# Gate, projection and pool products of the mixer moved to token-major layout, with the pool scale loaded as a broadcast row

A Trainium2 kernel in Tile, reviewed for correctness before it was run.

## The reference

~~~python
import jax, jax.numpy as jnp
from jax import lax
import numpy as np
D_MODEL = 1024
BATCH = 1
SEQ = 256
DEPTH = 1
RMS_EPS = 1e-5
N_BRANCHES = 3
GMLP_WIDTH = D_MODEL
GMLP_HEADS = 8
GMLP_HEAD_DIM = GMLP_WIDTH // GMLP_HEADS
CHUNK = 128
POOL_WIDTH = D_MODEL
POOL_WINDOWS = (2, 4, 8, 16)
POOL_GROUPS = len(POOL_WINDOWS)
POOL_GROUP_DIM = POOL_WIDTH // POOL_GROUPS
CONV_WIDTH = D_MODEL
CONV_K = 3
SPLIT_POINTS = (
    GMLP_WIDTH,
    2 * GMLP_WIDTH,
    2 * GMLP_WIDTH + POOL_WIDTH,
    2 * GMLP_WIDTH + POOL_WIDTH + CONV_WIDTH,
    2 * GMLP_WIDTH + POOL_WIDTH + 2 * CONV_WIDTH,
    2 * GMLP_WIDTH + POOL_WIDTH + 3 * CONV_WIDTH,
)
IN_COLS = 2 * GMLP_WIDTH + POOL_WIDTH + 3 * CONV_WIDTH + N_BRANCHES * D_MODEL
N_EXPERTS = 32
TOP_K = 4
D_FF = D_MODEL
SWIGLU_LIMIT = 7.0
SWIGLU_ALPHA = 1.702
MOE_BLOCK = 128
kernel_name = "hybrid_gmlp_pool_conv_moe_adaln"
def rms_norm(x, g):
    xf = x.astype(jnp.float32)
    y = xf * lax.rsqrt(jnp.mean(xf * xf, axis=-1, keepdims=True) + RMS_EPS)
    return (y * g.astype(jnp.float32)).astype(x.dtype)
def gmlp_branch(u, v, norm_g, ws, bs, w_proj):
    bsz, seq, _ = v.shape
    u = jax.nn.gelu(u)
    v = rms_norm(jax.nn.gelu(v), norm_g)
    vb = v.reshape(bsz, seq // CHUNK, CHUNK, GMLP_HEADS, GMLP_HEAD_DIM)
    causal = jnp.tril(jnp.ones((CHUNK, CHUNK), dtype=bool))
    ws_m = jnp.where(causal[None], ws, jnp.zeros_like(ws))
    s = jnp.einsum('hts,bcshd->bcthd', ws_m, vb) + jnp.transpose(bs)[:, :, None]
    return (u * s.reshape(bsz, seq, GMLP_WIDTH)) @ w_proj
def pool_branch(p, pool_w, pool_scale):
    bsz, seq, _ = p.shape
    pf = p.astype(jnp.float32)
    cs = jnp.cumsum(pf, axis=1)
    pos = jnp.arange(seq)
    diffs = []
    for gi, w in enumerate(POOL_WINDOWS):
        sl = slice(gi * POOL_GROUP_DIM, (gi + 1) * POOL_GROUP_DIM)
        cs_g = cs[:, :, sl]
        lag = jnp.pad(cs_g, ((0, 0), (w, 0), (0, 0)))[:, :seq]
        cnt = jnp.minimum(pos + 1, w).astype(jnp.float32)[None, :, None]
        diffs.append((cs_g - lag) / cnt - pf[:, :, sl])
    d = jnp.stack(diffs, axis=2).astype(p.dtype)
    y = jnp.einsum('bsgc,gce->bsge', d, pool_w).reshape(bsz, seq, POOL_WIDTH)
    return y * pool_scale
def conv_branch(xc, b_gate, c_gate, conv_w, w_proj):
    z = c_gate * xc
    zp = jnp.pad(z, ((0, 0), (CONV_K - 1, 0), (0, 0)))
    seq = z.shape[1]
    conv = sum(conv_w[k] * zp[:, k:k + seq] for k in range(CONV_K))
    return (b_gate * conv) @ w_proj
def hybrid_mixer(h, w_in, gmlp_norm_g, gmlp_ws, gmlp_bs, w_proj_a, pool_w, pool_scale,
                 conv_w, w_proj_c, w_out):
    z = jnp.einsum('bsd,dn->bsn', h, w_in)
    u, v, p, xc, b_gate, c_gate, gates = jnp.split(z, SPLIT_POINTS, axis=-1)
    ya = gmlp_branch(u, v, gmlp_norm_g, gmlp_ws, gmlp_bs, w_proj_a)
    yb = pool_branch(p, pool_w, pool_scale)
    yc = conv_branch(xc, b_gate, c_gate, conv_w, w_proj_c)
    ga, gb, gc = jnp.split(jax.nn.sigmoid(gates), N_BRANCHES, axis=-1)
    return (ga * ya + gb * yb + gc * yc) @ w_out
def moe_ffn(h, router_w, router_b, w_gu, b_gu, w_down, b_down):
    bsz, seq, d = h.shape
    n_tok = bsz * seq
    n_assign = n_tok * TOP_K
    n_rows = n_assign + N_EXPERTS * MOE_BLOCK
    n_blocks = n_rows // MOE_BLOCK
    t = h.reshape(n_tok, d)
    logits = (t @ router_w + router_b).astype(jnp.float32)
    top_vals, top_idx = lax.top_k(logits, TOP_K)
    gate_w = jax.nn.softmax(top_vals, axis=-1)
    flat_e = top_idx.reshape(-1).astype(jnp.int32)
    flat_tok = jnp.repeat(jnp.arange(n_tok, dtype=jnp.int32), TOP_K)
    order = jnp.argsort(flat_e)
    sorted_e = flat_e[order]
    sorted_tok = flat_tok[order]
    w_sorted = gate_w.reshape(-1)[order].astype(h.dtype)
    counts = jnp.bincount(flat_e, length=N_EXPERTS).astype(jnp.int32)
    padded = ((counts + MOE_BLOCK - 1) // MOE_BLOCK) * MOE_BLOCK
    pad_end = jnp.cumsum(padded)
    pad_start = pad_end - padded
    grp_start = jnp.cumsum(counts) - counts
    rank = jnp.arange(n_assign, dtype=jnp.int32) - grp_start[sorted_e]
    dest = pad_start[sorted_e] + rank
    row_tok = jnp.zeros((n_rows,), jnp.int32).at[dest].set(sorted_tok)
    xs = t[row_tok].reshape(n_blocks, MOE_BLOCK, d)
    block_start = jnp.arange(n_blocks, dtype=jnp.int32) * MOE_BLOCK
    block_e = jnp.minimum(jnp.searchsorted(pad_end, block_start, side='right'), N_EXPERTS - 1)
    def expert_block(args):
        xb, e = args
        gu = xb @ w_gu[e] + b_gu[e]
        gate, up = jnp.split(gu, 2, axis=-1)
        gate = jnp.minimum(gate, SWIGLU_LIMIT)
        up = jnp.clip(up, -SWIGLU_LIMIT, SWIGLU_LIMIT)
        glu = gate * jax.nn.sigmoid(SWIGLU_ALPHA * gate)
        return ((up + 1.0) * glu) @ w_down[e] + b_down[e]
    ys = lax.map(expert_block, (xs, block_e)).reshape(n_rows, d)
    y_assign = ys[dest] * w_sorted[:, None]
    out = jax.ops.segment_sum(y_assign, sorted_tok, num_segments=n_tok)
    return out.reshape(bsz, seq, d)
def setup_inputs(seed: int = 0) -> dict:
    key = jax.random.key(seed)
    ks = jax.random.split(key, 24)
    f32 = jnp.float32
    L, D = DEPTH, D_MODEL
    def nrm(k, shape, s):
        return jax.random.normal(k, shape, f32) * s
    return {
        "x": nrm(ks[0], (BATCH, SEQ, D), 1.0),
        "c": nrm(ks[1], (BATCH, D), 1.0),
        "norm1_g": 1.0 + nrm(ks[2], (L, D), 0.05),
        "ada_w": nrm(ks[3], (L, D, 6 * D), 0.2 * D ** -0.5),
        "ada_b": nrm(ks[4], (L, 6 * D), 0.02),
        "w_in": nrm(ks[5], (L, D, IN_COLS), D ** -0.5),
        "gmlp_norm_g": 1.0 + nrm(ks[6], (L, GMLP_WIDTH), 0.05),
        "gmlp_ws": nrm(ks[7], (L, GMLP_HEADS, CHUNK, CHUNK), CHUNK ** -0.5),
        "gmlp_bs": 1.0 + nrm(ks[8], (L, GMLP_HEADS, CHUNK), 0.05),
        "w_proj_a": nrm(ks[9], (L, GMLP_WIDTH, D), GMLP_WIDTH ** -0.5),
        "pool_w": nrm(ks[10], (L, POOL_GROUPS, POOL_GROUP_DIM, POOL_GROUP_DIM), POOL_GROUP_DIM ** -0.5),
        "pool_scale": 1.0 + nrm(ks[11], (L, POOL_WIDTH), 0.05),
        "conv_w": nrm(ks[12], (L, CONV_K, CONV_WIDTH), CONV_K ** -0.5),
        "w_proj_c": nrm(ks[13], (L, CONV_WIDTH, D), CONV_WIDTH ** -0.5),
        "w_out": nrm(ks[14], (L, D, D), D ** -0.5),
        "norm2_g": 1.0 + nrm(ks[15], (L, D), 0.05),
        "router_w": nrm(ks[16], (L, D, N_EXPERTS), D ** -0.5),
        "router_b": nrm(ks[17], (L, N_EXPERTS), 0.01),
        "exp_w_gu": nrm(ks[18], (L, N_EXPERTS, D, 2 * D_FF), D ** -0.5),
        "exp_b_gu": nrm(ks[19], (L, N_EXPERTS, 2 * D_FF), 0.02),
        "exp_w_down": nrm(ks[20], (L, N_EXPERTS, D_FF, D), D_FF ** -0.5),
        "exp_b_down": nrm(ks[21], (L, N_EXPERTS, D), 0.02),
        "final_g": 1.0 + nrm(ks[22], (D,), 0.05),
    }
def reference(x, c, norm1_g, ada_w, ada_b, w_in, gmlp_norm_g, gmlp_ws, gmlp_bs, w_proj_a,
              pool_w, pool_scale, conv_w, w_proj_c, w_out, norm2_g, router_w, router_b,
              exp_w_gu, exp_b_gu, exp_w_down, exp_b_down, final_g):
    cond = jax.nn.silu(c)
    for l in range(DEPTH):
        mods = cond @ ada_w[l] + ada_b[l]
        sh1, sc1, g1, sh2, sc2, g2 = [m[:, None, :] for m in jnp.split(mods, 6, axis=-1)]
        h = rms_norm(x, norm1_g[l]) * (1.0 + sc1) + sh1
        x = x + g1 * hybrid_mixer(h, w_in[l], gmlp_norm_g[l], gmlp_ws[l], gmlp_bs[l], w_proj_a[l],
                                  pool_w[l], pool_scale[l], conv_w[l], w_proj_c[l], w_out[l])
        h = rms_norm(x, norm2_g[l]) * (1.0 + sc2) + sh2
        x = x + g2 * moe_ffn(h, router_w[l], router_b[l], exp_w_gu[l], exp_b_gu[l],
                             exp_w_down[l], exp_b_down[l])
    return rms_norm(x, final_g)
_drawn_inputs = setup_inputs
def setup_inputs(seed=0):
    import zlib
    import numpy as np
    out = dict(_drawn_inputs(seed))
    spreads = {}
    factors = {'norm1_g': 6.489,
     'gmlp_norm_g': 64.0,
     'gmlp_bs': 64.0,
     'pool_scale': 53.695,
     'norm2_g': 108.337,
     'router_b': 200.0,
     'exp_b_gu': 200.0,
     'exp_b_down': 200.0}
    for name, (base, spread) in spreads.items():
        noise = np.random.default_rng([zlib.crc32(name.encode()), seed]).standard_normal(out[name].shape)
        drawn = base * np.exp(spread * noise) if base else spread * noise
        out[name] = __import__('jax').numpy.asarray(drawn.astype(out[name].dtype))
    for name, factor in factors.items():
        out[name] = (out[name] * factor).astype(out[name].dtype)
    return out
~~~

## The kernel before

This version passed the check below.

Parts that the change does not touch are left out, as marked.

~~~python
from contextlib import ExitStack
import concourse.bass as bass
import concourse.tile as tile
from concourse import mybir
from concourse.masks import make_identity
from concourse._compat import with_exitstack
F32 = mybir.dt.float32
F32R = mybir.dt.float32r
BF16 = mybir.dt.bfloat16
I32 = mybir.dt.int32
U32 = mybir.dt.uint32
AF = mybir.ActivationFunctionType
OP = mybir.AluOpType
AX = mybir.AxisListType
PE = mybir.EngineType.PE
PSUM = bass.MemoryType.PSUM
P = 128
D = 1024
KB = D // P
T = 256
TT = T // P
FF = 1024
NE = 32
TOPK = 4
NP = NE // 2
HEADS = 8
EPS = 1e-5
FINE = 3
SPILL = 12
LIMIT = 7.0
ALPHA = 1.702
CHUNK_ELEMS = 4096
RING = 7
TA, TB = 3, 5
WARM = [8,0,4,0,2]
ON_PE = [4, 7, 8, 10]
ON_PE = {("ada1", q) for q in ON_PE if q < 4} | {("ada23", q - 4) for q in ON_PE if q >= 4}
ROOM = {'u': 1, 'gA': 1, 'pA': 1, 'p': 1, 'gB': 0.75, 'pw': 0.5, 'xc': 0.5, 'C': 1, 'B': 1, 'gC': 1, 'pC': 1, 'wo': 1}
WINDOWS = (2, 4, 8, 16)
PAD = 16
CAP_E = 64
GRP = 32
# ... lines 43 to 58 left out
def trunk(ctx: ExitStack, tc: tile.TileContext, x, c, norm1_g, ada_w, ada_b, w_in, gmlp_norm_g, gmlp_ws,
# ... lines 60 to 62 left out
    V, S, G, TE = nc.vector, nc.scalar, nc.gpsimd, nc.tensor
    keep = ctx.enter_context(tc.tile_pool(name="keep", bufs=1))
    ringp = ctx.enter_context(tc.tile_pool(name="ring", bufs=1))
    big = ctx.enter_context(tc.tile_pool(name="big", bufs=1))
    psa = ctx.enter_context(tc.tile_pool(name="psa", bufs=4, space=PSUM))
    psc = ctx.enter_context(tc.tile_pool(name="psc", bufs=2, space=PSUM))
    psb = ctx.enter_context(tc.tile_pool(name="psb", bufs=2, space=PSUM))
    ctx.enter_context(tc.manual_schedule())
    def vbank():
        return psa.tile([P, 512], F32, name="abank")
    def cbank():
        return psc.tile([P, 512], F32, name="cbank")
    def keep_clock(n, bank):
        if n == 0:
            return
# ... lines 78 to 80 left out
    turn6 = Turn([vbank] * 4 + [cbank] * 2)
    def abank():
        return turn6()()
    def bbank():
        return psb.tile([P, 512], F32, name="bbank")
    loads, got, place = [], [], []
    free_now = {}
    ring = ringp.tile([P, RING * CHUNK_ELEMS], F32, name="wchunk")
# ... lines 89 to 102 left out
    def issue(n):
        if not place:
            lay()
        while len(got) < len(loads):
# ... lines 107 to 113 left out
            else:
                if where not in free_now:
                    return
                t = free_now[where] or big.tile([P, CHUNK_ELEMS], F32, name=where)
# ... lines 118 to 120 left out
    held = set()
    def chunk(n):
        last[0] = max(n, last[0])
        issue(min(held | {last[0]}))
# ... lines 125 to 132 left out
    def load(dst, src):
        nc.sync.dma_start(dst, src)
    def blocks(t, k, n, off=0):
        return t[:, off:off + k * n].rearrange("p (k n) -> p k n", k=k)
    def rows_of(w, k0, k, c0, n):
# ... lines 138 to 142 left out
    Z = {n: i * D for i, n in enumerate(("u", "v", "p", "xc", "B", "C", "gA", "gB", "gC"))}
# ... lines 144 to 186 left out
    EXTRA = {(0, KB - 1): "rest", (1, KB - 2): "b2", (1, KB - 1): "b4"}
# ... lines 188 to 197 left out
    def add_gu(p, k):
        src = gu_rows(p, k // 2)[:, :, k % 2]
        def fn(t):
            c = 0
            for v in t if isinstance(t, list) else [t]:
                v = v.rearrange("p (e n) -> p e n", e=2)
                load(v, src[:, :, c:c + v.shape[2]])
                c += v.shape[2]
        gu_ids[p, k] = (add(fn, EXTRA.get((p, k))), None)
    def dn_rows(w, k0, k, c0, n):
        j, i = k0 // 4, k0 % 4
# ... lines 209 to 212 left out
    def add_dn(p, *slots):
# ... lines 214 to 221 left out
        for parts in slots:
# ... lines 223 to 225 left out
            for a in parts:
                dn_ids[p].append((i, off, a is parts[-1]) + a)
                off += 2 * a[1] * a[3]
    for p in range(NP):
# ... lines 230 to 246 left out
    xt = keep.tile([P, TT, D], F32, name="xt")
    ident = keep.tile([P, P], F32, name="ident")
    ones = keep.tile([P, P], F32, name="ones")
    vec1 = keep.tile([P, 32], F32, name="vec1")
    vec2 = keep.tile([P, 40], F32, name="vec2")
    vec3 = keep.tile([P, 24], F32, name="vec3")
    C_, N1, A1 = 0, 8, 16
    GG, PS_, CW = 0, 8, 16
    N2, A2 = 0, 8
    mod1 = keep.tile([P, 2, KB], F32, name="mod1")
    mod2 = keep.tile([P, 2 * KB], F32, name="mod2")
    a1 = keep.tile([P, KB], F32, name="a1")
    a2 = keep.tile([P, KB], F32, name="a2")
    rw = keep.tile([P, KB, NE], F32, name="rw")
    lgb = keep.tile([P, NE], F32, name="lgb")
    sh2 = mod2[:, :KB]
    idents = keep.tile([P, NE], F32, name="idents")
    cond = keep.tile([P, KB], F32, name="cond")
    firsts = keep.tile([P, 1], F32, name="firsts")
    nhalf = keep.tile([P, 2], F32, name="nhalf")
    st = keep.tile([P, 64], F32, name="st")
    invc = keep.tile([P, PAD], F32, name="invc")
    b4 = Carve(big.tile([P, CHUNK_ELEMS], F32, name="b4"))
    sigs = Turn([b4(T) for _ in range(8)])
    zp = [b4(PAD + T) for _ in range(2)]
    pads = Turn(zp)
    sums = Turn([b4(PAD + T) for _ in range(2)])
    hfs = Turn([b4(T) for _ in range(2)])
    vrow1, vrow2 = b4(P, rows=32), b4(P, rows=40)
    bsr = b4.t[:1, 8 * T:8 * T + D]
    wsr = big.tile([P, D], F32, name="row").rearrange("p (h s) -> p h s", h=HEADS)
    def vrows(dst, o, src):
        n = src.shape[0] // P
        load(dst[o:o + n], src.rearrange("(k p) -> k p", p=P))
    def late_loads():
        vrows(vrow2, GG, gmlp_norm_g[0])
        vrows(vrow2, PS_, pool_scale[0])
        load(vrow2[CW:CW + 24], conv_w[0].rearrange("w (k p) -> (w k) p", p=P))
        for o, v in ((N2, norm2_g[0]), (A2, ada_b[0, 3 * D:4 * D]), (A2 + KB, ada_b[0, 4 * D:5 * D])):
            load(vec3[:, o:o + KB].rearrange("p (j i) -> p j i", i=2), v.rearrange("(j p i) -> p j i", p=P, i=2))
        load(wsr, gmlp_ws[0].rearrange("h t s -> t h s"))
        load(bsr, gmlp_bs.rearrange("o h t -> o (h t)"))
        load(rw.rearrange("p (j i) e -> p j (i e)", i=2), router_w[0].rearrange("(j p i) e -> p j (i e)", p=P, i=2))
        load(lgb, router_b.to_broadcast([P, NE]))
    for tt in range(TT):
        load(xt[:, tt], x[0, tt * P:(tt + 1) * P, :])
    vrows(vrow1, C_, c[0])
    vrows(vrow1, N1, norm1_g[0])
    vrows(vrow1, A1, ada_b[0, :2 * D])
    V.memset(nhalf, -0.5)
    V.memset(ones, 1.0)
    make_identity(nc, ident)
    V.tensor_reduce(idents, ident.rearrange("p (g e) -> p e g", e=NE), AX.X, OP.add)
    V.tensor_reduce(firsts, ident.rearrange("p (g n) -> p n g", n=GRP)[:, 0], AX.X, OP.add)
    G.iota(invc, pattern=[[1, PAD]], base=1, channel_multiplier=0, allow_small_or_imprecise_dtypes=True)
    V.reciprocal(invc, invc)
    def rstd(r, m, w, table=False):
        t = st[:, 40:40 + w]
# ... lines 305 to 313 left out
    def mean_square(junk, in_, acc):
        S.activation(junk, in_, AF.Square, scale=D ** -0.5, accum_out=acc)
    issue(0)
    xn = big.tile([P, TT, D], F32, name="b3")
# ... lines 318 to 320 left out
    rstd(st[:, 10:12], st[:, 8:10], 2)
    pv = bbank()
    TE.transpose(pv[:, :32], vrow1, ident[:32, :32])
    S.activation(st[:, 0:8], pv[:, C_:C_ + 8], AF.Sigmoid)
    V.tensor_tensor(cond, pv[:, C_:C_ + 8], st[:, 0:8], op=OP.mult)
    keep_clock(WARM[0], bbank)
    for h in range(2):
        s = slice(h * 512, (h + 1) * 512)
        S.activation(xn[:, 0, s], xt[:, 0, s], AF.Copy, scale=st[:, 10:11])
        V.tensor_scalar(xn[:, 1, s], xt[:, 1, s], st[:, 11:12], None, op0=OP.mult)
    V.tensor_copy(vec1, pv[:, :32])
    table(AF.Gelu_apprx_tanh)
    xT = big.tile([P, KB, T], F32, name="b2")
    def turn_x(b):
        ph = vbank()
        for k in range(2):
            for tt in range(TT):
                kk = 2 * b + k
                TE.transpose(ph[:, k * T + tt * P:k * T + (tt + 1) * P], xn[:, tt, kk * P:(kk + 1) * P], ident)
        S.activation(xT[:, 2 * b:2 * b + 2], ph.rearrange("p (k t) -> p k t", k=2), AF.Copy)
    hp = big.tile([P, 2, KB, T], F32R, name="b1")
    hhi, hlo = hp[:, 0], hp[:, 1]
    def half(h):
        return slice(h * 512, (h + 1) * 512)
    def to_pair(hi, lo, full):
        S.activation(hi, full, AF.Copy)
        V.tensor_tensor(lo, full, hi.bitcast(F32), op=OP.subtract)
    def weigh_rows(acc, w, k, first=False):
        if first:
# ... lines 350 to 352 left out
    def weigh_tiles(ps, w, i):
        for g in range(4):
            k = 4 * i + g
            TE.matmul(ps[g * GRP:(g + 1) * GRP], lhsT=cond[:, k:k + 1].to_broadcast([P, GRP]), rhs=w[:, k], start=i == 0, stop=i == 1,
                      skip_group_check=True)
    def to_cols(acc, by):
        pc = bbank()
        for b in range(4):
            TE.matmul(pc[:, b:b + 1], lhsT=acc[:, b * P:(b + 1) * P], rhs=by[:, :1], start=True, stop=True)
        return pc[:, :4]
    def of_block(v, k):
        return v[:, 2 * (k // 2) * P:2 * (k // 2 + 1) * P].rearrange("p (q i) -> p i q", i=2)[:, k % 2]
    def to_sums(acc, by):
        ps = bbank()
        for b in range(4):
            TE.matmul(ps[b * GRP:(b + 1) * GRP, :P], lhsT=by[:, :1].to_broadcast([P, GRP]), rhs=of_block(acc, b), start=True, stop=True)
        t = acc[:, :P]
        S.activation(t, ps[:, :P], AF.Copy)
        return t
    def turn_sums(t):
        pc = bbank()
        TE.transpose(pc[:, :P], t, ident)
        return pc[:, 0:P:GRP]
    def ada1_rows(q):
        w = blocks(chunk(ids["ada1", q]), KB, 512)
        ps = bbank()
        for i in range(2):
            if q == 0:
# ... lines 381 to 383 left out
    def ada1_cols(q):
        pc = to_cols(blocks(got[ids["ada1", q]], KB, 512)[:, 0], firsts)
        held.discard(ids["ada1", q])
        ks = slice(2 * q, 2 * q + 2)
        V.tensor_tensor(mod1[:, :, ks], pc.rearrange("p (s b) -> p s b", s=2),
                        vec1[:, A1:A1 + 16].rearrange("p (s b) -> p s b", s=2)[:, :, ks], op=OP.add)
        V.scalar_tensor_tensor(a1[:, ks], mod1[:, 1, ks], 1.0, vec1[:, N1 + 2 * q:N1 + 2 * q + 2], op0=OP.add, op1=OP.mult)
    def h_block(kk):
        hf, sc, sh = hfs(), a1[:, kk:kk + 1], mod1[:, 0, kk:kk + 1]
        S.activation(hhi[:, kk], xT[:, kk], AF.Identity, scale=sc, bias=sh)
        V.tensor_scalar(hf, xT[:, kk], sc, sh, op0=OP.mult, op1=OP.add)
        V.tensor_tensor(hlo[:, kk], hf, hhi[:, kk].bitcast(F32), op=OP.subtract)
    steps = []
    def split(w, a):
        t = big.tile([P, 2, 512], F32R, name="spl", bufs=4)
        hi, lo = (t[:, i].rearrange("p (a b) -> p a b", a=a) for i in range(2))
        S.activation(hi, w, AF.Copy)
        V.tensor_tensor(lo, w, hi.bitcast(F32), op=OP.subtract)
        return hi, lo
    def pair3(out_, ws, xs_, first, last_):
        n = len(ws)
        for i, ((wh, wl), (xh, xl)) in enumerate(zip(ws, xs_)):
            TE.matmul(out_, lhsT=wh, rhs=xh, start=first and i == 0, stop=False)
            TE.matmul(out_, lhsT=wh, rhs=xl, start=False, stop=False)
        for i, ((wh, wl), (xh, xl)) in enumerate(zip(ws, xs_)):
            TE.matmul(out_, lhsT=wl, rhs=xh, start=False, stop=last_ and i == n - 1)
    def col_item(name, m, pair, evac):
        cell = {}
        def one(hf):
            def prep():
                w = blocks(chunk(ids[name, m // 4]), KB, 512)
                if (name, m % 4, hf) == ("p", 3, 1):
                    held.discard(ids[name, m // 4])
                cell[hf] = split(w[:, 4 * hf:4 * hf + 4, (m % 4) * P:(m % 4 + 1) * P], 4)
            def mm():
                if hf == 0:
                    cell["ps"] = abank()[:, :T]
                hi, lo = cell[hf]
                pair3(cell["ps"], [(hi[:, k], lo[:, k]) for k in range(4)],
                      [(pair[:, 0, 4 * hf + k], pair[:, 1, 4 * hf + k]) for k in range(4)], hf == 0, hf == 1)
            steps.append((prep, mm, (lambda: evac(m, cell["ps"])) if hf else None, name))
        for hf in range(2):
            one(hf)
    def row_step(get, kk, banks, pair, evac, before=None):
        cell = {}
        def prep():
            cell["w"] = split(get().unsqueeze(1), 1)
            if before:
                before()
        def mm():
            if kk == 0:
                banks.extend(vbank() for _ in range(TT))
            hi, lo = (a[:, 0] for a in cell["w"])
            for tt in range(TT):
                s = slice(tt * P, (tt + 1) * P)
                TE.matmul(banks[tt], lhsT=pair()[:, 0, kk, s], rhs=hi, start=kk == 0, stop=False)
                TE.matmul(banks[tt], lhsT=pair()[:, 1, kk, s], rhs=hi, start=False, stop=False)
            for tt in range(TT):
                s = slice(tt * P, (tt + 1) * P)
                TE.matmul(banks[tt], lhsT=pair()[:, 0, kk, s], rhs=lo, start=False, stop=kk == KB - 1)
        steps.append((prep, mm, evac, "v"))
    due = []
    def later(k, fn):
        due.append((at + k, fn))
    def other(fn, after=None):
        steps.append((None, fn, after, None))
    vcell = {}
    ap_ = {}
    def v_evac(h):
        if "t" not in vcell:
            vcell["t"] = big.tile([P, TT, D], F32, name="b3")
            ap_["a"] = big.tile([P, 2, KB, T], F32R, name="b2")
        s = half(h)
        def gelu(tt):
            S.activation(vcell["t"][:, tt, s], vcell[h][tt], AF.Gelu_apprx_tanh)
        def square(tt):
            o = 12 + 2 * h + tt
            mean_square(ap_["a"][:, 0, 4 * h + 2 * tt:4 * h + 2 * tt + 2], vcell["t"][:, tt, s].rearrange("p (a b) -> p a b", a=2),
                        st[:, o:o + 1])
        for tt in range(TT):
            later(tt, lambda tt=tt: gelu(tt))
            later(3 + tt, lambda tt=tt: square(tt))
    def v_norm():
        G.tensor_tensor(st[:, 12:14], st[:, 12:14], st[:, 14:16], op=OP.add)
        G.tensor_scalar(st[:, 12:14], st[:, 12:14], EPS, None, op0=OP.add)
        rstd(st[:, 14:16], st[:, 12:14], 2)
    def v_scale():
        vt = vcell["t"]
        S.activation(vt[:, 0], vt[:, 0], AF.Copy, scale=st[:, 14:15])
        V.tensor_scalar(vt[:, 1], vt[:, 1], st[:, 15:16], None, op0=OP.mult)
    vcell[0], vcell[1] = [], []
    walls = []
    us = {}
    def u_item(h, m):
        cell = {}
        def prep():
            w = blocks(chunk(ids["u", h]), 4, D)
            if m == KB - 1:
                held.discard(ids["u", h])
            cell["w"] = split(w[:, :, m * P:(m + 1) * P], 4)
        def mm():
            cell["ps"] = ps = (abank if h else cbank)()[:, :T]
            hi, lo = cell["w"]
            pair3(ps, [(hi[:, k], lo[:, k]) for k in range(4)], [(hhi[:, 4 * h + k], hlo[:, 4 * h + k]) for k in range(4)], True, True)
        def evac():
            if h == 0:
                us[m] = sigs()
                S.activation(us[m], cell["ps"], AF.Copy)
                return
            V.tensor_tensor(us[m], cell["ps"], us[m], op=OP.add)
            later(2, lambda: S.activation(us[m], us[m], AF.Gelu_apprx_tanh))
            if m == 4:
                v_norm()
            if m == 6:
                v_scale()
        steps.append((prep, mm, evac, "u"))
    sp = {}
    def spatial_setup():
        ps = {}
        def turn(b):
            ps[b] = bbank()
            for h in range(4):
                TE.transpose(ps[b][:, h * P:(h + 1) * P], wsr[:, 4 * b + h], ident)
        def turned(b):
            if b == 0:
                sp["w"] = big.tile([P, HEADS, P], F32, name="x4", bufs=2)
# ... lines 510 to 513 left out
        def bias(b):
            ps[b] = bbank()
            TE.matmul(ps[b], lhsT=ones[0:1], rhs=bsr[0:1, b * 512:(b + 1) * 512], start=True, stop=True)
        def biased(b):
            if b == 0:
                sp["b"] = big.tile([P, HEADS, P], F32, name="x4", bufs=2)
            V.tensor_copy(sp["b"][:, 4 * b:4 * b + 4], ps[b].rearrange("p (h t) -> p h t", h=4))
        def vectors():
            ps[2] = bbank()
            TE.transpose(ps[2][:, :40], vrow2, ident[:40, :40])
        def to_vec2():
            V.tensor_copy(vec2, ps[2][:, :40])
            for z in zp:
                G.memset(z[:, :PAD], 0.0)
# ... lines 528 to 554 left out
    v_steps(3)
    def spatial(m):
        vt, wsT = vcell["t"], sp["w"]
        ps = sp[m] = bbank()
        for tt in range(TT):
            TE.matmul(ps[:, tt * P:(tt + 1) * P], lhsT=vt[:, tt, m * P:(m + 1) * P], rhs=wsT[:, m],
                      start=True, stop=True)
    def gate_u(m):
        bsb, ps = sp["b"], sp[m]
        s = hfs()
# ... lines 565 to 569 left out
    class Act:
        def __getitem__(self, k):
            return ap_["a"][k]
    apair = Act()
    setup = spatial_setup()
    for m in range(KB):
        u_item(1, m)
        for s in setup[m:m + 1]:
            other(*s)
        if m == KB - 1:
            other(lambda: spatial(0), lambda: gate_u(0))
    spread = []
    rows = {}
    def ada23(j):
        n = ids["ada23", j]
        w = blocks(chunk(n), KB, 512)
        cell = {}
        if 2 <= j < 6:
            acc = w[:, 0]
# ... lines 589 to 591 left out
        if pe:
            def tiles():
                ps = bbank()
                for i in range(2):
                    weigh_tiles(ps, w, i)
                if 2 <= j < 6:
                    S.activation(acc, ps, AF.Copy)
                else:
                    V.tensor_tensor(acc, ps, acc, op=OP.add)
            spread.append((1, tiles))
        for k in range(0 if pe else KB):
            spread.append((1, lambda k=k: weigh_rows(acc, w[:, k], k, k == 0 and 2 <= j < 6)))
        def cols():
            cell["t"] = to_sums(acc, firsts if pe else ones)
        def turn_cols():
            cell["pc"] = turn_sums(cell["t"])
            held.discard(n)
        def cols_evac():
            u = 4 * (j - 2)
            V.tensor_tensor(mod2[:, u:u + 4], cell["pc"], vec3[:, A2 + u:A2 + u + 4], op=OP.add)
            if j == 3:
                ps = cell["pl"] = bbank()[:, :NE]
                for k in range(KB):
                    TE.matmul(ps, lhsT=sh2[:, k:k + 1].to_broadcast([P, P]), rhs=rw[:, k], start=k == 0, stop=k == KB - 1)
                V.tensor_tensor(lgb, ps, lgb, op=OP.add)
            if j == 5:
                V.scalar_tensor_tensor(a2, mod2[:, KB:], 1.0, vec3[:, N2:N2 + 8], op0=OP.add, op1=OP.mult)
                V.tensor_tensor(rw, rw, a2.unsqueeze(2).to_broadcast([P, KB, NE]), op=OP.mult)
        def weighed():
            if 2 <= j < 6:
                later(4, cols)
                later(6, turn_cols)
                later(8, cols_evac)
                return
            held.discard(n)
            if j == 1:
                later(4, gate1_rows)
        spread.append((0, weighed))
    def gate1_rows():
        sp["g1"] = big.tile([P, D], F32, name="x4", bufs=2)
        to_rows(0, sp["g1"])
    def gate_bias(j):
        if j % 2 == 0:
            rows["t"] = big.tile([P, D], F32, name="row")
        rows[j] = r = rows["t"][:, half(j % 2)]
        G.memset(r, 0.0)
        S.dma_start(r[0:1], ada_b[:, 2 * D + j * 512:2 * D + (j + 1) * 512])
    def to_rows(j, out_):
        for h in range(2):
            row_out(out_, h, row_product(j, h, bbank))
    def row_out(out_, h, pb):
        S.activation(out_[:, half(h)], pb, AF.Copy)
    def row_product(j, h, bank):
        pb = bank()
        by = firsts.to_broadcast([P, P]) if ("ada23", j + h) in ON_PE else ones
        TE.matmul(pb, lhsT=by, rhs=rows[j + h], start=True, stop=True)
        return pb
    mix = {}
    sig = {}
    def sig_evac(m, ps):
        sig[m] = sigs()
        S.activation(sig[m], ps, AF.Sigmoid)
    def pa_evac(m, ps):
        if "t" not in mix:
            mix["t"] = big.tile([P, KB, T], F32, name="b3")
        V.tensor_tensor(mix["t"][:, m], ps, sig[m], op=OP.mult)
    def p_evac(m, ps):
        w = WINDOWS[m // 2]
        pp = pads()
        S.activation(pp[:, PAD:], ps, AF.Copy)
        s, lag = pp, 1
        while lag < w:
            n = sums()
            lo = 2 * lag - 1
            V.tensor_tensor(n[:, lo:], s[:, lo:], s[:, lo - lag:PAD + T - lag], op=OP.add)
            s, lag = n, 2 * lag
        d = hfs()
        V.scalar_tensor_tensor(d, s[:, PAD:], 1.0 / w, pp[:, PAD:], op0=OP.mult, op1=OP.subtract)
        V.tensor_tensor(d[:, :w - 1], s[:, PAD:PAD + w - 1], invc[:, :w - 1], op=OP.mult)
        V.tensor_tensor(d[:, :w - 1], d[:, :w - 1], pp[:, PAD:PAD + w - 1], op=OP.subtract)
        later(2, lambda: to_pair(ap_["a"][:, 0, m], ap_["a"][:, 1, m], d))
    def pool_item(g):
        cell = {}
        def prep():
            n = ids["pw", g // 2]
            cell["w"] = split(blocks(chunk(n), 2, T, off=512 * (g % 2)), 2)
            if g % 2:
                held.discard(n)
        def mm(e):
            hi, lo = cell["w"]
            cell[e] = abank()[:, :T]
            pair3(cell[e], [(hi[:, k, e * P:(e + 1) * P], lo[:, k, e * P:(e + 1) * P]) for k in range(2)],
                  [(apair[:, 0, 2 * g + k], apair[:, 1, 2 * g + k]) for k in range(2)], True, True)
        def evac(e):
            m = 2 * g + e
            V.scalar_tensor_tensor(sig[m], cell[e], vec2[:, PS_ + m:PS_ + m + 1], sig[m], op0=OP.mult, op1=OP.mult)
            V.tensor_tensor(mix["t"][:, m], mix["t"][:, m], sig[m], op=OP.add)
        for e in range(2):
            steps.append((prep if e == 0 else None, lambda e=e: mm(e), lambda e=e: evac(e), "pw"))
    cv = {}
    def xc_evac(m, ps):
        cv[m] = sigs()
        S.activation(cv[m], ps, AF.Copy)
    def c_evac(m, ps):
        z = pads()
        V.tensor_tensor(z[:, PAD:], ps, cv[m], op=OP.mult)
        S.activation(cv[m], z[:, PAD - 2:PAD - 2 + T], AF.Copy, scale=vec2[:, CW + m:CW + m + 1])
        for i in (1, 2):
            V.scalar_tensor_tensor(cv[m], z[:, PAD - 2 + i:PAD - 2 + i + T], vec2[:, CW + 8 * i + m:CW + 8 * i + m + 1],
                                   cv[m], op0=OP.mult, op1=OP.add)
    def b_evac(m, ps):
        V.tensor_tensor(cv[m], ps, cv[m], op=OP.mult)
        to_pair(ap_["a"][:, 0, m], ap_["a"][:, 1, m], cv[m])
    fin = {}
    def pc_evac(m, ps):
        if "p" not in fin:
            fin["p"] = big.tile([P, 2, KB, T], F32R, name="b1")
        V.tensor_tensor(sig[m], ps, sig[m], op=OP.mult)
        V.tensor_tensor(sig[m], mix["t"][:, m], sig[m], op=OP.add)
        to_pair(fin["p"][:, 0, m], fin["p"][:, 1, m], sig[m])
    PIECES = ((0, 512), (512, 256), (768, 256))
    x1T = {}
    wo_banks = [[] for _ in PIECES]
    wtt = {}
    def wo_evac(i):
        c0, n = PIECES[i]
        s = slice(c0, c0 + n)
        for tt in range(TT):
            V.tensor_tensor(wtt["t"][:, tt, :n], wo_banks[i][tt][:, :n], sp["g1"][:, s], op=OP.mult)
        for tt in range(TT):
            V.tensor_tensor(xt[:, tt, s], xt[:, tt, s], wtt["t"][:, tt, :n], op=OP.add)
    def wo_square(i):
        c0, n = PIECES[i]
        for tt in range(TT):
            o = 48 + 2 * i + tt
            mean_square(wtt["t"][:, tt, :n], xt[:, tt, c0:c0 + n], st[:, o:o + 1])
    def turn_x1(k):
        if k == 0:
            x1T["t"] = big.tile([P, KB, T], F32, name="b3")
        a = bbank()
        x1T[k] = ps = (a[:, :T], bbank()[:, :T] if k == 6 else a[:, T:])
        for tt in range(TT):
            for j in range(2):
                TE.transpose(ps[j][:, tt * P:(tt + 1) * P], of_block(xt[:, tt], k + j), ident)
    def turned_x1(k):
        V.tensor_copy(x1T["t"][:, k], x1T[k][0])
# ... lines 738 to 743 left out
    def first_logits():
        x1T["l"] = abank()[:, :T]
        for k in range(4):
            TE.matmul(x1T["l"][k * NE:(k + 1) * NE], lhsT=rw[:, k], rhs=x1T["t"][:, k], start=True, stop=True)
    def first_logits_out():
        ps, x1T["l"] = x1T["l"], wtt["t"][:, 0, 256:]
        S.activation(x1T["l"], ps, AF.Copy)
    def add_first_logits():
        pl.extend(abank()[:, :NE] for _ in range(TT))
        for tt in range(TT):
            TE.matmul(pl[tt], lhsT=x1T["l"][:, tt * P:(tt + 1) * P], rhs=idents, start=True, stop=False)
    def wo_step(i, q):
        c0, n = PIECES[i]
        nk = 512 // n
        cell = {}
        def prep():
            w = blocks(chunk(ids["wo", c0 // 512]), KB, 512)
            cell["w"] = split(w[:, q * nk:(q + 1) * nk, c0 % 512:c0 % 512 + n], nk)
        def mm():
            if q == 0:
                wo_banks[i].extend(abank() for _ in range(TT))
            hi, lo = cell["w"]
            for tt in range(TT):
                s, o = slice(tt * P, (tt + 1) * P), wo_banks[i][tt][:, :n]
                for j in range(nk):
                    kk = q * nk + j
                    for x, w in ((0, hi), (1, hi), (0, lo)):
                        TE.matmul(o, lhsT=fin["p"][:, x, kk, s], rhs=w[:, j], start=kk == 0 and w is hi and x == 0,
                                  stop=kk == KB - 1 and w is lo)
        steps.append((prep, mm, (lambda: wo_evac(i)) if q == KB // nk - 1 else None, "wo"))
    def after_pc():
        table(AF.Abs_reciprocal_sqrt)
        release("b2")
        wtt["t"] = big.tile([P, 2, 512], F32, name="x4", bufs=2)
    cols = {"gA": (hp, sig_evac), "pA": (apair, pa_evac), "p": (hp, p_evac), "gB": (hp, sig_evac), "xc": (hp, xc_evac),
            "C": (hp, c_evac), "B": (hp, b_evac), "gC": (hp, sig_evac), "pC": (apair, pc_evac)}
    nada = 0
    for o in order:
        if o == "ada":
            if nada in (0, 6):
                other(lambda n=nada: (gate_bias(n), gate_bias(n + 1)))
            other(lambda n=nada: ada23(n))
            nada += 1
            continue
        name, h = o
        if name == "pw":
            continue
        if name == "wo":
            if h == 0:
                other(after_pc)
                for q in range(8):
                    wo_step(0, q)
                    if q == 0:
                        other(lambda: release("b4"))
            else:
                for i in (1, 2):
                    for q in range(4):
                        wo_step(i, q)
                        if (i, q) == (1, 0):
                            other(lambda: wo_square(0))
                        if (i, q) in ((1, 2), (1, 3)):
                            other(lambda k=2 * q - 4: turn_x1(k), lambda k=2 * q - 4: turned_x1(k))
                        if (i, q) == (2, 0):
                            other(lambda: wo_square(1))
                        if (i, q) == (2, 2):
                            other(lambda: turn_x1(4), lambda: turned_x1(4))
                            other(first_logits, first_logits_out)
        elif name == "p":
            for i, m in enumerate((0, 2, 1, 3)):
                col_item("p", 4 * h + m, hp, p_evac)
                col_item("gB", 4 * h + i, hp, sig_evac)
        else:
            pair, ev = cols[name]
            for m in range(4 * h, 4 * h + 4):
                if name == "gB":
                    continue
                if (name, h) == ("xc", 0):
                    pool_item(m)
                col_item(name, m, pair, ev)
                if name == "gA" and m < KB - 1:
                    other(lambda i=m + 1: spatial(i), lambda i=m + 1: gate_u(i))
    AHEAD = 3
    n = len(steps)
    done = live = at = room = 0
    for i in range(n + 1):
        while done < n and live <= AHEAD and not any(i <= c and done >= b for c, b in walls):
            if steps[done][0]:
                steps[done][0]()
                live += 1
            done += 1
        if i < n:
            steps[i][1]()
            live -= bool(steps[i][0])
            at = i
            room += ROOM.get(steps[i][3], 0)
            room = min(room, 1.5)
            while spread and room >= spread[0][0]:
                c, f = spread.pop(0)
                room -= c
                f()
        at = i
        for f in [f for k, f in due if k <= i]:
            f()
        due[:] = [(k, f) for k, f in due if k > i]
        if i and steps[i - 1][2]:
            steps[i - 1][2]()
    pk = Carve(big.tile([P, D], F32, name="x4", bufs=2))
    pk2 = Carve(big.tile([P, D], F32, name="spl", bufs=4))
    bgu = big.tile([P, D], F32, name="spl", bufs=4)
    bgp = big.tile([P, D], F32R, name="spl", bufs=4)
    ohs = pk2(2 * TT * P).rearrange("p (i n) -> p i n", i=2)
    iota32 = pk(NE)
    G.iota(iota32, pattern=[[1, NE]], base=0, channel_multiplier=0, allow_small_or_imprecise_dtypes=True)
    iota1 = pk(P)
    G.iota(iota1, pattern=[[1, P]], base=1, channel_multiplier=0, allow_small_or_imprecise_dtypes=True)
    before = pk(P // 2).bitcast(BF16)
    G.affine_select(before, ones, pattern=[[1, P]], compare_op=OP.is_gt, fill=0.0, base=0, channel_multiplier=-1)
    ones_b = pk(P // 2).bitcast(BF16)
    V.tensor_copy(ones_b, ones)
    wo_square(2)
    sq_ = st[:, 48:54].rearrange("p (i t) -> p i t", t=TT)
    G.tensor_tensor(st[:, 54:56], sq_[:, 0], sq_[:, 1], op=OP.add)
    keep_clock(WARM[4], abank)
    g2 = [row_product(6, 0, abank)]
    turn_x1(6)
    V.scalar_tensor_tensor(st[:, 54:56], sq_[:, 2], EPS, st[:, 54:56], op0=OP.add, op1=OP.add)
    turned_x1(6)
    r2 = st[:, 56:58]
    rstd(r2, st[:, 54:56], 2, True)
    add_first_logits()
    logits(4, KB)
    g2.append(row_product(6, 1, abank))
    def by_tt(ap):
        return ap.rearrange("p (t e) -> p t e", t=TT)
# ... lines 878 to 880 left out
    xn_xs = big.tile([P, 2, TT, D], F32, name="b1")
    xn2 = xn_xs[:, 0]
    for h in range(2):
        for tt in range(TT):
            S.activation(xn2[:, tt, half(h)].rearrange("p (j i q) -> p j i q", j=2, i=2),
                         xt[:, tt, half(h)].rearrange("p (j q i) -> p j i q", j=2, i=2), AF.Copy, scale=r2[:, tt:tt + 1])
    for g in range(4):
        S.dma_start(bgu[g * GRP:(g + 1) * GRP], exp_b_gu[0][:, g // 2 * D:(g // 2 + 1) * D])
    xs = [x1T["t"][:, 4 * i:4 * i + 4].rearrange("p k t -> p (k t)").rearrange("p (k n) -> p k n", k=KB) for i in range(2)]
    def scale_shift(k, out_, in_):
        if k % 2:
            S.activation(out_, in_, AF.Identity, scale=a2[:, k:k + 1], bias=sh2[:, k:k + 1])
        else:
            V.tensor_scalar(out_, in_, a2[:, k:k + 1], sh2[:, k:k + 1], op0=OP.mult, op1=OP.add)
# ... lines 895 to 910 left out
    wk = {"g2b": big.tile([P, D], F32, name="x4", bufs=2)}
# ... lines 912 to 954 left out
    rest = [xn_xs[:, 1].rearrange("p t d -> p (t d)")] + [big.tile([P, D], F32, name=n, bufs=b) for n, b in (("spl", 4), ("row", 1))]
# ... lines 956 to 961 left out
    def more_work_tiles():
        b = Carve(big.tile([P, CHUNK_ELEMS], F32, name="b4"))
# ... lines 964 to 974 left out
    ex = keep.tile([P, P], F32R, name="ex")
# ... lines 976 to 1018 left out
    rest_of_routing = [lambda: one_hot(1), bias_pair, expert_of_group, softmax, weights, overflow]
    def add_rows(ps, tt, s, gate=False):
        if gate:
            t = wk["su"]()
# ... lines 1023 to 1081 left out
    def in_turn(p):
        return sorted(range(KB), key=lambda k: (p, k) in EXTRA)
    def add_bias(pg, tiled=True):
        for b in range(4):
            s = slice(2 * GRP * (b // 2), 2 * GRP * (b // 2 + 1))
# ... lines 1087 to 1129 left out
    def spill(e, blk, pg, wt_, act, xe):
# ... lines 1131 to 1170 left out
        scatter(wt)
    def spills(*bufs):
        pg = [abank() for _ in range(4)]
        most = nc.values_load(ovi[0:1, NE:NE + 1], min_val=0, max_val=T, skip_runtime_bounds_check_because=why)
# ... lines 1175 to 1193 left out
    for p in range(1, NP):
# ... lines 1195 to 1218 left out
        if p == SPILL:
            tail = Carve(big.tile([P, CHUNK_ELEMS], F32, name="b2"))
# ... lines 1221 to 1263 left out
_INS = ["x", "c", "norm1_g", "ada_w", "ada_b", "w_in", "gmlp_norm_g", "gmlp_ws", "gmlp_bs", "w_proj_a", "pool_w",
        "pool_scale", "conv_w", "w_proj_c", "w_out", "norm2_g", "router_w", "router_b", "exp_w_gu", "exp_b_gu",
        "exp_w_down", "exp_b_down", "final_g"]
def kernel(**inputs):
# ... lines 1268 to 1272 left out
    for name in _INS:
        a = _np.ascontiguousarray(inputs[name])
        arrays[f"in_{name}_dram"] = a
        args.append(nc.dram_tensor(f"in_{name}_dram", a.shape, mybir.dt.from_np(a.dtype), kind="ExternalInput").ap())
    args.append(nc.dram_tensor("out_0_dram", (1, T, D), F32, kind="ExternalOutput").ap())
# ... lines 1278 to 1282 left out
~~~

## The change

The change computes gA, pA, gB, gC, pC and the pool products with tokens on the partitions, in full 512-column banks, so that each half needs two wide evacuations where four narrow ones stood before. The gates share one fixed `sig` view of `b4`, and `mix["t"]` takes the same layout. The pool scale now varies along the free axis, so it is loaded as a broadcast row into an `x4` tile. The final sum is transposed back by `turn_sum` into the hi/lo pair that the output projection reads.

~~~diff
--- before.py
+++ after.py
@@ -279,9 +279,8 @@
         n = src.shape[0] // P
         load(dst[o:o + n], src.rearrange("(k p) -> k p", p=P))
     def late_loads():
         vrows(vrow2, GG, gmlp_norm_g[0])
-        vrows(vrow2, PS_, pool_scale[0])
         load(vrow2[CW:CW + 24], conv_w[0].rearrange("w (k p) -> (w k) p", p=P))
         for o, v in ((N2, norm2_g[0]), (A2, ada_b[0, 3 * D:4 * D]), (A2 + KB, ada_b[0, 4 * D:5 * D])):
             load(vec3[:, o:o + KB].rearrange("p (j i) -> p j i", i=2), v.rearrange("(j p i) -> p j i", p=P, i=2))
         load(wsr, gmlp_ws[0].rearrange("h t s -> t h s"))
@@ -423,26 +422,32 @@
                       [(pair[:, 0, 4 * hf + k], pair[:, 1, 4 * hf + k]) for k in range(4)], hf == 0, hf == 1)
             steps.append((prep, mm, (lambda: evac(m, cell["ps"])) if hf else None, name))
         for hf in range(2):
             one(hf)
-    def row_step(get, kk, banks, pair, evac, before=None):
+    def row_step(get, kk, banks, pair, evac, before=None, bank=vbank, name="v"):
         cell = {}
         def prep():
             cell["w"] = split(get().unsqueeze(1), 1)
             if before:
                 before()
         def mm():
             if kk == 0:
-                banks.extend(vbank() for _ in range(TT))
+                banks.extend(bank() for _ in range(TT))
             hi, lo = (a[:, 0] for a in cell["w"])
             for tt in range(TT):
                 s = slice(tt * P, (tt + 1) * P)
                 TE.matmul(banks[tt], lhsT=pair()[:, 0, kk, s], rhs=hi, start=kk == 0, stop=False)
                 TE.matmul(banks[tt], lhsT=pair()[:, 1, kk, s], rhs=hi, start=False, stop=False)
             for tt in range(TT):
                 s = slice(tt * P, (tt + 1) * P)
                 TE.matmul(banks[tt], lhsT=pair()[:, 0, kk, s], rhs=lo, start=False, stop=kk == KB - 1)
-        steps.append((prep, mm, evac, "v"))
+        steps.append((prep, mm, evac, name))
+    def row_item(name, h, pair, evac):
+        banks = []
+        def add_step(kk):
+            row_step(lambda: blocks(chunk(ids[name, h]), KB, 512)[:, kk], kk, banks, lambda: pair,
+                     (lambda: evac(h, banks)) if kk == KB - 1 else None, None, abank, name)
+        return [lambda kk=kk: add_step(kk) for kk in range(KB)]
     due = []
     def later(k, fn):
         due.append((at + k, fn))
     def other(fn, after=None):
@@ -646,16 +651,19 @@
         by = firsts.to_broadcast([P, P]) if ("ada23", j + h) in ON_PE else ones
         TE.matmul(pb, lhsT=by, rhs=rows[j + h], start=True, stop=True)
         return pb
     mix = {}
-    sig = {}
-    def sig_evac(m, ps):
-        sig[m] = sigs()
-        S.activation(sig[m], ps, AF.Sigmoid)
-    def pa_evac(m, ps):
+    sig = b4.t[:, :8 * T].rearrange("p (h t n) -> p h t n", h=2, t=TT)
+    def sig_evac(h, ps):
+        for tt in range(TT):
+            S.activation(sig[:, h, tt], ps[tt], AF.Sigmoid)
+    def pa_evac(h, ps):
         if "t" not in mix:
-            mix["t"] = big.tile([P, KB, T], F32, name="b3")
-        V.tensor_tensor(mix["t"][:, m], ps, sig[m], op=OP.mult)
+            mix["t"] = big.tile([P, 2, TT, 512], F32, name="b3")
+            mix["scale"] = big.tile([P, D], F32, name="x4", bufs=2)
+            S.dma_start(mix["scale"], pool_scale.to_broadcast([P, D]))
+        for tt in range(TT):
+            V.tensor_tensor(mix["t"][:, h, tt], ps[tt], sig[:, h, tt], op=OP.mult)
     def p_evac(m, ps):
         w = WINDOWS[m // 2]
         pp = pads()
         S.activation(pp[:, PAD:], ps, AF.Copy)
@@ -669,26 +677,33 @@
         V.scalar_tensor_tensor(d, s[:, PAD:], 1.0 / w, pp[:, PAD:], op0=OP.mult, op1=OP.subtract)
         V.tensor_tensor(d[:, :w - 1], s[:, PAD:PAD + w - 1], invc[:, :w - 1], op=OP.mult)
         V.tensor_tensor(d[:, :w - 1], d[:, :w - 1], pp[:, PAD:PAD + w - 1], op=OP.subtract)
         later(2, lambda: to_pair(ap_["a"][:, 0, m], ap_["a"][:, 1, m], d))
+    pool_banks = {}
     def pool_item(g):
         cell = {}
+        h, s = g // 2, slice(g % 2 * T, (g % 2 + 1) * T)
         def prep():
-            n = ids["pw", g // 2]
+            n = ids["pw", h]
             cell["w"] = split(blocks(chunk(n), 2, T, off=512 * (g % 2)), 2)
             if g % 2:
                 held.discard(n)
-        def mm(e):
+        def mm():
+            if g % 2 == 0:
+                pool_banks[h] = [abank() for _ in range(TT)]
             hi, lo = cell["w"]
-            cell[e] = abank()[:, :T]
-            pair3(cell[e], [(hi[:, k, e * P:(e + 1) * P], lo[:, k, e * P:(e + 1) * P]) for k in range(2)],
-                  [(apair[:, 0, 2 * g + k], apair[:, 1, 2 * g + k]) for k in range(2)], True, True)
-        def evac(e):
-            m = 2 * g + e
-            V.scalar_tensor_tensor(sig[m], cell[e], vec2[:, PS_ + m:PS_ + m + 1], sig[m], op0=OP.mult, op1=OP.mult)
-            V.tensor_tensor(mix["t"][:, m], mix["t"][:, m], sig[m], op=OP.add)
-        for e in range(2):
-            steps.append((prep if e == 0 else None, lambda e=e: mm(e), lambda e=e: evac(e), "pw"))
+            for x, w in ((0, hi), (1, hi), (0, lo)):
+                for tt in range(TT):
+                    for k in range(2):
+                        TE.matmul(pool_banks[h][tt][:, s], lhsT=apair[:, x, 2 * g + k, tt * P:(tt + 1) * P], rhs=w[:, k],
+                                  start=x == 0 and w is hi and k == 0, stop=w is lo and k == 1)
+        def evac():
+            for tt in range(TT):
+                v = sig[:, h, tt]
+                V.tensor_tensor(v, pool_banks[h][tt], v, op=OP.mult)
+                V.tensor_tensor(v, v, mix["scale"][:, half(h)], op=OP.mult)
+                V.tensor_tensor(mix["t"][:, h, tt], mix["t"][:, h, tt], v, op=OP.add)
+        steps.append((prep, mm, evac if g % 2 else None, "pw"))
     cv = {}
     def xc_evac(m, ps):
         cv[m] = sigs()
         S.activation(cv[m], ps, AF.Copy)
@@ -702,14 +717,26 @@
     def b_evac(m, ps):
         V.tensor_tensor(cv[m], ps, cv[m], op=OP.mult)
         to_pair(ap_["a"][:, 0, m], ap_["a"][:, 1, m], cv[m])
     fin = {}
-    def pc_evac(m, ps):
+    def turn_sum(h, b):
+        ps = bbank()
+        for j in range(2):
+            for tt in range(TT):
+                o = (2 * j + tt) * P
+                TE.transpose(ps[:, o:o + P], sig[:, h, tt, (2 * b + j) * P:(2 * b + j + 1) * P], ident)
+        for j in range(2):
+            m = 4 * h + 2 * b + j
+            to_pair(fin["p"][:, 0, m], fin["p"][:, 1, m], ps[:, j * T:(j + 1) * T])
+    def pc_evac(h, ps):
         if "p" not in fin:
             fin["p"] = big.tile([P, 2, KB, T], F32R, name="b1")
-        V.tensor_tensor(sig[m], ps, sig[m], op=OP.mult)
-        V.tensor_tensor(sig[m], mix["t"][:, m], sig[m], op=OP.add)
-        to_pair(fin["p"][:, 0, m], fin["p"][:, 1, m], sig[m])
+        for tt in range(TT):
+            v = sig[:, h, tt]
+            V.tensor_tensor(v, ps[tt], v, op=OP.mult)
+            V.tensor_tensor(v, mix["t"][:, h, tt], v, op=OP.add)
+        for b in range(2):
+            later(4 + b, lambda b=b: turn_sum(h, b))
     PIECES = ((0, 512), (512, 256), (768, 256))
     x1T = {}
     wo_banks = [[] for _ in PIECES]
     wtt = {}
@@ -792,9 +819,9 @@
             if h == 0:
                 other(after_pc)
                 for q in range(8):
                     wo_step(0, q)
-                    if q == 0:
+                    if q == 4:
                         other(lambda: release("b4"))
             else:
                 for i in (1, 2):
                     for q in range(4):
@@ -808,21 +835,29 @@
                         if (i, q) == (2, 2):
                             other(lambda: turn_x1(4), lambda: turned_x1(4))
                             other(first_logits, first_logits_out)
         elif name == "p":
+            gate = row_item("gB", h, hp, sig_evac)
             for i, m in enumerate((0, 2, 1, 3)):
                 col_item("p", 4 * h + m, hp, p_evac)
-                col_item("gB", 4 * h + i, hp, sig_evac)
+                for k in range(2):
+                    gate[2 * i + k]()
+        elif name == "gB":
+            continue
+        elif name in ("gA", "pA", "gC", "pC"):
+            pair, ev = cols[name]
+            for kk, add_step in enumerate(row_item(name, h, pair, ev)):
+                add_step()
+                i = 4 * h + kk // 2 + 1
+                if name == "gA" and kk % 2 and i < KB:
+                    other(lambda i=i: spatial(i), lambda i=i: gate_u(i))
         else:
             pair, ev = cols[name]
-            for m in range(4 * h, 4 * h + 4):
-                if name == "gB":
-                    continue
-                if (name, h) == ("xc", 0):
-                    pool_item(m)
+            for i, m in enumerate(range(4 * h, 4 * h + 4)):
+                if (name, h) == ("xc", 0) and i % 2 == 0:
+                    pool_item(i)
+                    pool_item(i + 1)
                 col_item(name, m, pair, ev)
-                if name == "gA" and m < KB - 1:
-                    other(lambda i=m + 1: spatial(i), lambda i=m + 1: gate_u(i))
     AHEAD = 3
     n = len(steps)
     done = live = at = room = 0
     for i in range(n + 1):
~~~

## The check

The check is the build for the chip, then a run in the instruction-level simulator with its race detector on. The run must end, and the outputs must be finite and agree with the reference within bounds. The ways it can end:

A. it passes
B. a data race: two accesses to the same memory (SBUF, PSUM or DRAM) that nothing orders, a PSUM bank conflict among them
C. a semaphore race: a wait that different increments can meet, or an increment or clear that is not ordered with a wait and can change what the wait sees
D. deadlock or hang: instructions wait on each other for ever, whether the build finds the cycle, the simulator stops, or the run times out
E. NaN or inf turns up in an output or on the way
F. wrong values: finite, but they differ from the reference by more than the check allows
G. a read of memory that was never written or still holds another tile's data, or an access out of bounds
H. the build refuses the kernel: no space, an operand or instruction that the hardware rules do not allow, or a check of the builder such as low-precision accumulation
I. the chip stops the program with an error

## The review, before the run

**Least trusted: `vrow2`.** It is a 40-row carve of `b4`.
- Before the change three loads filled it: GG rows 0–7, PS_ rows 8–15 and CW rows 16–39.
- The change deletes `vrows(vrow2, PS_, pool_scale[0])` and leaves the layout alone (`GG, PS_, CW = 0, 8, 16`).
- The reader is also unchanged: `TE.transpose(ps[2][:, :40], vrow2, ident[:40, :40])`, then `V.tensor_copy(vec2, ps[2][:, :40])`.
- Rows 8–15 of those 128 columns now have no visible writer. This is the first tile of tag `b4`, and `bsr` touches only row 0 at columns 2048–3071. With carving from offset 0 in order, `vrow2` sits near column 3776. No memset of it is shown.

The simulator holds NaN in those rows. The Trainium skill, "TensorE: Matmul & The Clock Gate", describes the transpose as a matmul of the data with an identity. The unwritten rows are therefore in the contraction. If it is evaluated as a product, NaN times 0 spoils all 40 columns, including the conv taps that `c_evac` reads. If it is a pure move, `vec2[:, 8:16]` still receives NaN, although nothing shown uses it any more. Either way the PE reads never-written bytes early, before the new gate code matters.

**Checked and found safe**
- `sig` over `sigs`: both span 8·T = 2048 columns. gA half 0 overwrites slots 0–3 after kk=7, and `gate_u(3)` was emitted after kk=5. Half 1 overwrites slots 4–7 after `gate_u(7)`.
- `xc` slots: pool items 0 and 1 consume half 0 before `xc` 0 and 1 write slots 0–1. Items 2 and 3 consume half 1 before slots 4–7 are written.
- PSUM banks: the half 0 gB pair is followed by p1, p2, p3 and the next p0, and is evacuated during that p0 step, before the next gB pair is allocated. Six banks suffice.
- Pool accumulation: the even group closes with `stop=w is lo and k == 1` before the odd group's start clears the bank's written bits. Data in columns 0–255 stay, and nothing accumulates on them again.
- Pool indices: `lhsT` is channels × 128 tokens, `rhs` is channels × 256 outputs, and column `g % 2 * T` of half `g // 2` is right.
- `row_step`: chunk block kk pairs with `pair[:, ·, kk]`, the same mapping as `col_item`.
- `x4`, two slots: w and b end with gA. Then scale and g1 are live together, scale ends with the pool, and wtt takes its slot.
- Scale load: `pool_scale.to_broadcast([P, D])` has the form already used for `router_b`.
- `turn_sum` timing: let pC half 1 end at step s. `pc_evac` runs at s+1, so the turns fall due at s+5 and s+6. `wo_step(0, 4)` is at s+6 at the earliest and its matmul follows the first turn. Blocks 6 and 7 come later still.
- `release("b4")`, now after q=4, is at s+7, after the last transpose that reads `sig`.
- `to_pair` from PSUM: the subtraction has one PSUM and one SBUF input.
- Split tiles: each pool item is now one step, so its tile is no longer held for a second step.
- Numerics: the same three-product hi/lo scheme is used, only with operands swapped.

**Residual doubts**
- `pw` now gives four 0.5 credits, not eight, so `spread` work may slip by a few steps. The ada chunks are held longer, but the ring has seven places.
- `turn_sum` adds a momentary `bbank` user beside ada's `cell["pc"]`. Two slots should do unless two ada evacuations overlap.

The remaining uncertainty is how the hole in `vrow2` is reported: as the unwritten read itself, or as the NaN it produces.

Chances: A 8%, B 2%, C 1%, D 4%, E 38%, F 2%, G 42%, H 2%, I 1%.

Forecast: G

## The result

The version produced NaN or inf.

~~~text
NonfiniteError: bbank_708 has 1024 nan elements, 20%
~~~

## The repair

A later version passed the same check. Against the failing version:

~~~diff
--- before.py
+++ after.py
@@ -242,22 +242,22 @@
             add_dn(p - 1, *([[(4 * j, 4, 0, D)] for j in range(2)] if FINE <= p < NP - 1 else
                             [[(2 * q, 2, 0, D)] for q in range(4)] if p < FINE else
                             [[(k, 4, c, 512)] for c in (0, 512) for k in (0, 4)]))
     add_dn(NP - 1, [(0, 4, 0, 512)], [(4, 2, 0, 512), (6, 2, 0, 512)], [(0, 4, 512, 256), (4, 4, 512, 256)],
            [(0, 4, 768, 256), (4, 2, 768, 256), (6, 2, 768, 256)])
     xt = keep.tile([P, TT, D], F32, name="xt")
     ident = keep.tile([P, P], F32, name="ident")
     ones = keep.tile([P, P], F32, name="ones")
     vec1 = keep.tile([P, 32], F32, name="vec1")
-    vec2 = keep.tile([P, 40], F32, name="vec2")
+    vec2 = keep.tile([P, 32], F32, name="vec2")
     vec3 = keep.tile([P, 24], F32, name="vec3")
     C_, N1, A1 = 0, 8, 16
-    GG, PS_, CW = 0, 8, 16
+    GG, CW = 0, 8
     N2, A2 = 0, 8
     mod1 = keep.tile([P, 2, KB], F32, name="mod1")
     mod2 = keep.tile([P, 2 * KB], F32, name="mod2")
     a1 = keep.tile([P, KB], F32, name="a1")
     a2 = keep.tile([P, KB], F32, name="a2")
     rw = keep.tile([P, KB, NE], F32, name="rw")
     lgb = keep.tile([P, NE], F32, name="lgb")
     sh2 = mod2[:, :KB]
     idents = keep.tile([P, NE], F32, name="idents")
@@ -266,19 +266,19 @@
     nhalf = keep.tile([P, 2], F32, name="nhalf")
     st = keep.tile([P, 64], F32, name="st")
     invc = keep.tile([P, PAD], F32, name="invc")
     b4 = Carve(big.tile([P, CHUNK_ELEMS], F32, name="b4"))
     sigs = Turn([b4(T) for _ in range(8)])
     zp = [b4(PAD + T) for _ in range(2)]
     pads = Turn(zp)
     sums = Turn([b4(PAD + T) for _ in range(2)])
     hfs = Turn([b4(T) for _ in range(2)])
-    vrow1, vrow2 = b4(P, rows=32), b4(P, rows=40)
+    vrow1, vrow2 = b4(P, rows=32), b4(P, rows=32)
     bsr = b4.t[:1, 8 * T:8 * T + D]
     wsr = big.tile([P, D], F32, name="row").rearrange("p (h s) -> p h s", h=HEADS)
     def vrows(dst, o, src):
         n = src.shape[0] // P
         load(dst[o:o + n], src.rearrange("(k p) -> k p", p=P))
     def late_loads():
         vrows(vrow2, GG, gmlp_norm_g[0])
         load(vrow2[CW:CW + 24], conv_w[0].rearrange("w (k p) -> (w k) p", p=P))
         for o, v in ((N2, norm2_g[0]), (A2, ada_b[0, 3 * D:4 * D]), (A2 + KB, ada_b[0, 4 * D:5 * D])):
@@ -519,21 +519,21 @@
         def bias(b):
             ps[b] = bbank()
             TE.matmul(ps[b], lhsT=ones[0:1], rhs=bsr[0:1, b * 512:(b + 1) * 512], start=True, stop=True)
         def biased(b):
             if b == 0:
                 sp["b"] = big.tile([P, HEADS, P], F32, name="x4", bufs=2)
             V.tensor_copy(sp["b"][:, 4 * b:4 * b + 4], ps[b].rearrange("p (h t) -> p h t", h=4))
         def vectors():
             ps[2] = bbank()
-            TE.transpose(ps[2][:, :40], vrow2, ident[:40, :40])
+            TE.transpose(ps[2][:, :32], vrow2, ident[:32, :32])
         def to_vec2():
-            V.tensor_copy(vec2, ps[2][:, :40])
+            V.tensor_copy(vec2, ps[2][:, :32])
             for z in zp:
                 G.memset(z[:, :PAD], 0.0)
         return [(lambda: turn(0), lambda: turned(0)), (lambda: turn(1), lambda: turned(1)),
                 (lambda: bias(0), lambda: biased(0)), (lambda: bias(1), lambda: biased(1)), (vectors, to_vec2)]
     def shift_scale(q, *between):
         other(lambda: ada1_rows(q))
         for i, b in enumerate(between):
             b()
             if i == (len(between) - 1) // 2:
~~~

## Which parts matter

Each of these was run through the same check:

- only the part of the repair at lines 251 to 254 (from `vec2 = keep.tile([P, 40], F32, name="vec2")`) of the failing version: was refused by the build ("AssertionError: tensor_copy free size mismatch: AP[0] has 32 elements per partition, AP[1] has 40 elements per partition /   line 1314, in kernel: trunk(tc, *args) /   line 884, in trunk: steps[i - 1][2]()")
- only the part of the repair at lines 275 to 275 (from `vrow1, vrow2 = b4(P, rows=32), b4(P, rows=40)`) of the failing version: was refused by the build ("IndexError: slice (Some(16), Some(40), None) for dimension 0 is out of range [0, 32] for [32, 128] /   line 124, in chunk: issue(min(held | {last[0]})) /   line 118, in issue: fn(t)")
- only the part of the repair at lines 528 to 530 (from `TE.transpose(ps[2][:, :40], vrow2, ident[:40, :40])`) of the failing version: was refused by the build ("AssertionError: matmul contraction dimension (K) mismatch: lhsT has 40, rhs has 32 /   line 1314, in kernel: trunk(tc, *args) /   line 870, in trunk: steps[i][1]()")
- the repair without its part at lines 251 to 254 (from `vec2 = keep.tile([P, 40], F32, name="vec2")`) of the failing version: was refused by the build ("IndexError: slice (Some(16), Some(40), None) for dimension 0 is out of range [0, 32] for [32, 128] /   line 124, in chunk: issue(min(held | {last[0]})) /   line 118, in issue: fn(t)")
- the repair without its part at lines 275 to 275 (from `vrow1, vrow2 = b4(P, rows=32), b4(P, rows=40)`) of the failing version: was refused by the build ("AssertionError: matmul contraction dimension (K) mismatch: lhsT has 40, rhs has 32 /   line 1314, in kernel: trunk(tc, *args) /   line 870, in trunk: steps[i][1]()")
- the repair without its part at lines 528 to 530 (from `TE.transpose(ps[2][:, :40], vrow2, ident[:40, :40])`) of the failing version: was refused by the build ("AssertionError: matmul contraction dimension (K) mismatch: lhsT has 32, rhs has 40 /   line 1314, in kernel: trunk(tc, *args) /   line 870, in trunk: steps[i][1]()")

## Why

**The fault.** The change deletes `vrows(vrow2, PS_, pool_scale[0])` and leaves the layout it belonged to.
- `GG, PS_, CW = 0, 8, 16` still places the conv taps at rows 16–39 and the norm gain at rows 0–7.
- `vrow2` is still `b4(P, rows=40)`, and `TE.transpose(ps[2][:, :40], vrow2, ident[:40, :40])` still reads all 40 rows.
- Rows 8–15 have lost their only printed writer.

`vrow2` is carved from the first printed tile named `b4`. No earlier tile's bytes lie there. The never-written rows are simply delivered as NaN.

**How the message arises.** `vectors` is element 4 of the list that `spatial_setup` returns. `setup[m:m+1]` therefore queues it behind `u_item(1, 4)`, ahead of the first of the new gate, pool and projection products. Its output view is 128 partitions × 40 columns, which is 5120 elements. Eight missing rows become eight columns, 8 × 128 = 1024 elements. 1024 / 5120 is 20%, exactly what is reported for `bbank_708`. Over the whole 512-column bank, 1024 would be under 2%.

The count also shows that the simulator moved the values. Had NaN been multiplied by the identity's zeros and summed, all 40 columns would be NaN. The conv taps and the norm gain therefore came through without NaN. Two instructions touch this view: the transpose that writes it and `V.tensor_copy(vec2, ps[2][:, :40])` that reads it. The message does not say which one raised the error.

**The repair.** It closes the hole by compacting the layout.
- `GG, CW = 0, 8` moves the taps to rows 8–31.
- `rows=32` makes 8 + 24 loaded rows fill the tile exactly.
- The transpose and copy shrink to 32 columns, and `vec2` shrinks to match.

Every row read is now written, so this is a cure and not a mask. The new offset serves both sides, because `late_loads` and `c_evac` both use `CW`.

**What the runs of parts decide.** Each part alone, and the repair without any one part, was refused by the build over mismatched shapes: 32 against 40 in the copy, 32 against 40 in the contraction, or rows 16–40 out of a 32-row tile. They show that the three parts must agree in size and go together. No part reached the simulator, so they do not rank the parts by effect on the NaN. The cause rests on the deleted line, the count and the full repair's pass.

**Smaller cures, not run.** Restoring the deleted load would write all 40 rows at the cost of an unused transfer. A memset of `vrow2` before the loads would also remove the NaN, leaving eight dead columns.

**What has nothing to do with it.** The repair touches none of `row_item`, the fixed `sig` view, the new pool accumulation, `turn_sum` or the later `release("b4")`. The later version passed with them unchanged.

**Not settled.** Whether the NaN would have gone further is open. The change removes the printed reader of `vec2[:, PS_ + m:PS_ + m + 1]`, and no other printed line reads columns 8–15, but some lines are left out.

## On a chip

On the printed code the harm is probably nil if the transpose only moves values: stale SBUF bytes would land in columns 8–15 of `vec2`, which no printed line reads any more. The skill page "TensorE: Matmul & The Clock Gate" describes the transpose as a matmul against an identity, and nothing shown settles whether stale NaN or inf bits could reach the other columns on silicon. No chip run is shown.

## The review in hindsight

The review found the fault at once and named the deleted load, the unchanged offsets, the unchanged reader and the eight orphan rows. The step that decided it was following the tile whose load disappeared to the reader that still took all 40 rows.

It then chose G over E. Of its own lines, "This is the first tile of tag `b4`" means that no earlier tile's bytes are there, and "The simulator holds NaN in those rows" means that the read, where it is let through as in this transpose, yields NaN. Here the first complaint was about a non-finite value. The review kept "the unwritten read itself" as a possible report.

It left open whether the transpose spoils all 40 columns or only eight. The 1024 of 5120 elements in the message answers it: only eight.

The checks of banks, `sig` reuse and `turn_sum` timing agree with the later version's pass.

## What to carry to other kernels

When a change deletes a load into a packed staging tile, list the rows that remain written and compare them with the rows its bulk reader takes; if the hole is closed by compacting, offsets, tile height, transpose width and destination width must agree. A dead value still counts, since a bulk transpose or copy reads the hole even if nobody uses the result. In this simulator a hole in a first-use tile that is read by `TE.transpose` shows up as NaN in the transpose's output, and here, where the transpose moved the values, the NaN count divided by the 128 output partitions gave the number of missing rows.
